# A change to a kernel

A Trainium2 kernel in raw Bass. Each change is traced through the code before it is run; then its result is given, and at the end why.

## The inputs

From the reference program:

~~~python
D_MODEL = 2048
BATCH = 1
SEQ = 256
DEPTH = 1
HEAD_DIM = 128
N_HEADS = 4
BRANCH_WIDTH = N_HEADS * HEAD_DIM
N_BRANCHES = 4
DIFF_DIM = HEAD_DIM // 2
IDX_HEADS = 16
IDX_DIM = 64
TOPK_MAX = 256
DILATED_CONFIGS = ((128, 1), (512, 4), (2048, 16))
N_BUCKETS = 32
MAX_DISTANCE = 2048
BLOCK_Q = 128
RMS_EPS = 1e-6
N_BIAS_HEADS = 3 * N_HEADS
QKV_COLS = 3 * BRANCH_WIDTH
IN_SIZES = (N_BRANCHES * BRANCH_WIDTH, N_BRANCHES * D_MODEL, QKV_COLS, IDX_HEADS * IDX_DIM,
            IDX_DIM, IDX_HEADS, QKV_COLS, N_HEADS, QKV_COLS, QKV_COLS)
IN_OFFSETS = tuple(int(o) for o in np.cumsum(IN_SIZES)[:-1])
N_IN = int(sum(IN_SIZES))
MIX_WIDTH = D_MODEL
GROUP_WIDTH = MIX_WIDTH // 4
N_HEADS_PER_MIXER = GROUP_WIDTH // HEAD_DIM
CHUNK = 128
SHORT_CONV = 3
CONFORMER_CONV = 31
POOL_WINDOWS = (2, 4, 8, 16)
POOL_GROUP = GROUP_WIDTH // len(POOL_WINDOWS)
D_FF = ((8 * D_MODEL // 3 + 255) // 256) * 256
PLE_DIM = 256
EPS = 1e-6
A_COLS = 2 * GROUP_WIDTH
def setup_inputs(seed=0):
    out = dict(first_inputs(seed))
    for name, value in second_inputs(seed + 1).items():
        if name != "x":
            out[name + "_2"] = value
    return out
def setup_inputs(seed=0):
    import zlib
    import numpy as np
    out = dict(_drawn_inputs(seed))
    spreads = {}
    factors = {'diff_lk1': 5.892,
     'diff_lq2': 6.225,
     'diff_subln_w': 3.534,
     'sgu_ln_g_2': 6.134,
     'sgu_ln_b_2': 33.152,
     'sgu_b_2': 4.474,
     'cf_conv_b_2': 5.005,
     'cf_ln_g_2': 3.726,
     'cf_ln_b_2': 8.0,
     'norm_ple_g_2': 34.9,
     'pool_scale_2': 3.158,
     'norm_ffn_g_2': 3.449}
    for name, (base, spread) in spreads.items():
        noise = np.random.default_rng([zlib.crc32(name.encode()), seed]).standard_normal(out[name].shape)
        drawn = base * np.exp(spread * noise) if base else spread * noise
        out[name] = jnp.asarray(drawn.astype(out[name].dtype))
    for name, factor in factors.items():
        out[name] = (out[name] * factor).astype(out[name].dtype)
    return out
~~~

## The kernel

This version passes the check below. Parts that the changes do not touch are left out, as marked.

~~~python
from contextlib import ExitStack
import numpy as np
import concourse.bass as bass
from concourse import mybir
F32 = mybir.dt.float32
F32R = mybir.dt.float32r
I32 = mybir.dt.int32
ACT = mybir.ActivationFunctionType
ALU = mybir.AluOpType
AX = mybir.AxisListType
NEG = -1.0e30
TAKEN = -3.0e38
EPS = 1e-6
R = 5
H = 4
AHEAD = 3
WARM = 5
CHUNK = 7
UNIT = 2048
GELU = float(0.044715 * np.sqrt(2 / np.pi))
WIDE, NARROW = slice(0, 256), slice(256, 384)
# ... lines 22 to 32 left out
class Group:
    def __init__(self, number, name, kind, W, cols, parts, first):
        self.number, self.name, self.kind, self.W, self.cols, self.parts = number, name, kind, W, cols, parts
        self.first, self.last = first, first + len(parts) - 1
        self.by_act = name[0] in ("narrow", "qi", "v", "q", "gate", "v2", "scc", "proj", "ple")
# ... lines 38 to 40 left out
def plan(A):
    groups, units = [], []
    def group(name, kind, W, cols, parts):
        g = Group(len(groups), name, kind, W, cols, parts, len(units))
        groups.append(g)
# ... lines 46 to 54 stand in the diff
        group(("q", i), "T", w_in, base, K16)
        group(("k", i), "T", w_in, base + 512, K16)
    for f in range(4):
        for b in range(4):
            group(("gate", 4 * f + b), "N", w_in, 2048 + 2048 * b + 512 * f, K16)
            group(("branch", 4 * f + b), "N", A["w_branch"][0, b], 512 * f, [[(k, 4 * b + k) for k in range(4)]])
    for f in range(4):
        group(("out", f), "N", A["w_out"][0], 512 * f, K16)
    for h in range(2):
        group(("cf", h), "T", w_in2, (2560 + 256 * h, 3072 + 256 * h), K16)
    group(("v2", 0), "N", w_in2, 512, K16)
    for name, col in (("u2", 0), ("zd", 3584), ("scc", 2048), ("sch", 1024), ("bg", 1536)):
        group((name, 0), "T", w_in2, col, K16)
    for f in range(4):
        group(("out2", f), "N", A["w_out_2"][0], 512 * f, [K16[q] for q in MIX_ORDER])
    def down(js, turn):
        for f in range(4):
            group(("down", 4 * turn + f), "N", A["w_down_2"][0], 512 * f,
                  [[(4 * j + k, 4 * (j % 4) + k) for k in range(4)] for j in js])
    for j in range(11):
        group(("fg", j), "N", A["w_gate_2"][0], 512 * j, K16)
        if j in (4, 8):
            down(range(j - 4, j), j // 4 - 1)
        group(("fu", j), "N", A["w_up_2"][0], 512 * j, K16)
    for f in range(4):
        group(("proj", f), "N", A["w_ple_proj_2"][0], 512 * f, [[(0, 0), (1, 1)]])
    down((8, 9, 10), 2)
    for f in range(4):
        group(("ple", f), "N", A["w_ple_gate_2"][0], 512 * f, K16)
# ... lines 84 to 88 left out
def build_hybrid(nc, A, C, out, scratch):
    with ExitStack() as ctx:
        def sem(name):
            return ctx.enter_context(nc.semaphore(name))
        def sb(name, shape, dt=F32, where=None):
            return (where or ctx).enter_context(nc.sbuf_tensor(name, shape, dt))
        hi = [sb(f"hi{i}", [128, UNIT], F32R) for i in range(H)]
        raw, lo = [], []
        for i in range(R):
            with ExitStack() as here:
                raw.append(sb(f"raw{i}", [128, UNIT], F32, here))
            lo.append(sb(f"lo{i}", [128, UNIT], F32R))
        XH = sb("XH", [128, 16, 256], F32R)
        XL = sb("XL", [128, 16, 256], F32R)
        YH = sb("YH", [128, 16, 256], F32R)
        YL = sb("YL", [128, 16, 256], F32R)
        ID = sb("ID", [128, 128])
# ... lines 106 to 116 left out
        with ExitStack() as p1:
            X0 = sb("X0", [128, 2, 2048], F32, p1)
# ... lines 119 to 185 left out
        psA = ctx.enter_context(nc.psum_tensor("psA", [128, 2, 1024], F32))
        psB = ctx.enter_context(nc.psum_tensor("psB", [128, 2, 1024], F32))
# ... lines 188 to 191 left out
        quads = [c4(x) for x in (psA[:, 0, :], psA[:, 1, :], psB[:, 0, :], psB[:, 1, :])]
        SPREAD = psB[:, 1, 0:64].rearrange("p (t c) -> p t c", t=2)
        FB, ssp, NW, rx, w0 = small(4), small(4), small(16), small(2), small(2)
# ... lines 195 to 201 left out
        r1, sr, v2, w2_, rr_, hr2, r2h, hr3, r5 = [small(2) for _ in range(9)]
        gm, gv, gy, gw = small(8), small(8), small(8), small(8)
        FC = small(64)
        WI2 = WI.rearrange("p (t c) -> p t c", t=2)
# ... lines 206 to 211 stand in the diff
        id_landed, vr_landed, rb_landed, oh_landed, fc_landed = [sem(n + "_landed") for n in ("id", "vr", "rb", "oh", "fc")]
        rb_filled, zeros_made, squares_made, rx_made = sem("rb_filled"), sem("zeros_made"), sem("squares_made"), sem("rx_made")
        rd_made, rx_spread, rx_copied, ki_made = sem("rd_made"), sem("rx_spread"), sem("rx_copied"), sem("ki_made")
        nw_turned, nw_made, x_turned, xh_made, xl_made = [sem(n) for n in ("nw_turned", "nw_made", "x_turned", "xh_made", "xl_made")]
        vec_turned, vec_made, sub_made = sem("vec_turned"), sem("vec_made"), sem("sub_made")
        bias_dotted, bias_made, bias_out, bt_landed = [sem(n) for n in ("bias_dotted", "bias_made", "bias_out", "bt_landed")]
        z_tanh = sem("z_tanh")
        spread_done, wi_made, ff_made = sem("spread_done"), sem("wi_made"), sem("ff_made")
        lam_dot, lam_exp = sem("lam_dot"), sem("lam_exp")
        index_dotted, relu_made, index_added = sem("index_dotted"), sem("relu_made"), sem("index_added")
        softlog_made, ls_made, cum_dotted, cq_made = [sem(n) for n in ("softlog_made", "ls_made", "cum_dotted", "cq_made")]
        lsb_made, cum2_dotted, nm_made = sem("lsb_made"), sem("cum2_dotted"), sem("nm_made")
        logits_dotted, logits_read, max_made, exp_made = [sem(n) for n in ("logits_dotted", "logits_read", "max_made", "exp_made")]
        probs_turned, probs_copied, comb_made = sem("probs_turned"), sem("probs_copied"), sem("comb_made")
        values_dotted, heads_read, subsq_made, diff_scaled = [sem(n) for n in ("values_dotted", "heads_read", "subsq_made", "diff_scaled")]
        flip_turned, flip_high, flip_low = sem("flip_turned"), sem("flip_high"), sem("flip_low")
        merged_made, fw_landed = sem("merged_made"), sem("fw_landed")
        xr_landed = [sem(f"xr_landed{i}") for i in range(4)]
        ss1_made, h_made, ss2_made, ss3_made, ss4_made, ss5_made = [sem(n) for n in (
            "ss1_made", "h_made", "ss2_made", "ss3_made", "ss4_made", "ss5_made")]
        srd_made, sb_dotted, sb_made = sem("srd_made"), sem("sb_dotted"), sem("sb_made")
        ln_landed, bs_landed, pw_landed, sw_landed = [sem(n + "_landed") for n in ("ln", "bs", "pw", "sw")]
        sw_turned, sw_made = sem("sw_turned"), sem("sw_made")
        cf_tanh, conv_taps, cm_dotted, cm_made, ca_centered, cv_squared = [sem(n) for n in (
            "cf_tanh", "conv_taps", "cm_dotted", "cm_made", "ca_centered", "cv_squared")]
        var_dotted, ca_normed, cn_tanh, cn_made = [sem(n) for n in ("var_dotted", "ca_normed", "cn_tanh", "cn_made")]
        gelu_sq, gelu_in, gelu_th = sem("gelu_sq"), sem("gelu_in"), sem("gelu_th")
        sgu_mean, sgu_sq, sgu_scale, sgu_norm, sgu_v_made = [sem(n) for n in (
            "sgu_mean", "sgu_sq", "sgu_scale", "sgu_norm", "sgu_v_made")]
        spatial_dotted, sgu_made, pool_ready, pool_dotted = [sem(n) for n in (
            "spatial_dotted", "sgu_made", "pool_ready", "pool_dotted")]
        mix_high, mix_low, short_taps = sem("mix_high"), sem("mix_low"), sem("short_taps")
        ffn_scales, p_landed, p_turned, ph_made, pt_made = [sem(n) for n in (
            "ffn_scales", "p_landed", "p_turned", "ph_made", "pt_made")]
        fg_tanh, ple_scale, ple_tanh, ple_sum, fg_landed = [sem(n) for n in (
            "fg_tanh", "ple_scale", "ple_tanh", "ple_sum", "fg_landed")]
        r5_made, scaled_act, scaled_dve, out_stored = [sem(n) for n in ("r5_made", "scaled_act", "scaled_dve", "out_stored")]
        groups, units = plan(A)
        n_units = len(units)
# ... lines 251 to 257 stand in the diff
        def done(name):
            return named[name].last + 1
# ... lines 260 to 270 stand in the diff
        TURN3 = {347 + 3 * f: f for f in range(4)}
        TURNH = {named[("fu", j)].last + 2: j for j in range(11)}
        TAPS = [(j, c) for j in range(31) for c in range(2)]
        CONV = {177 + 9 * h + i: (h, TAPS[2 + CHUNK * i if i else 0:2 + CHUNK * i + CHUNK]) for h in range(2) for i in range(9)}
# ... lines 275 to 288 left out
        def vec(name):
            return A[name].rearrange("a (r c) -> (a r) c", c=128)
        def cols(f):
            return X[:, :, 512 * f:512 * f + 512]
        def scale_cols(gcol, f):
            return [VC[:, gcol + 4 * f + k:gcol + 4 * f + k + 1] for k in range(4)]
# ... lines 295 to 305 stand in the diff
                places = [(g.cols, 512)] if isinstance(g.cols, int) else [(c, 256) for c in g.cols or ()]
                if g.kind == "narrow":
                    places = [(12800, 80), (14416, 4)]
                width = sum(n for _, n in places)
                dst = raw[slot][:, 0:nk * width].rearrange("p (k n) -> p k n", k=nk)
                if u >= R:
                    e.wait_ge(unit_done, u - R + 1)
                at = 0
                for c, n in places:
                    e.dma_start(dst[:, :, at:at + n], w[:, :, c:c + n]).then_inc(raw_landed[slot], 16)
# ... lines 316 to 320 left out
        def gpsimd_program(e):
            for dst, src in ((VR[0:16, :], vec("norm_w")), (VR[16:32, :], vec("norm_mix_g_2")),
# ... lines 323 to 325 left out
                             (VR[80:81, :], A["diff_subln_w"]),
                             (VR[81:93, :], A["sc_conv_w_2"].rearrange("a j (r c) -> (a j r) c", c=128)),
                             (CR[:, :], A["cf_conv_w_2"].rearrange("a j (r c) -> (a j r) c", c=128)),
# ... lines 329 to 331 left out
            e.dma_start(RB[0:32, :], A["rel_bias"]).then_inc(rb_landed, 16)
            for dst, src in ((OH[0:33, :, :], C["c_oh"]), (CM[:, :], C["c_cm"]), (FB, rows(A["fox_b_f"], 4)),
                             (LQ[:, 0:64], rows(A["diff_lq1"], 64)), (LQ[:, 64:128], rows(A["diff_lk1"], 64)),
                             (LQ[:, 128:192], rows(A["diff_lq2"], 64)), (LQ[:, 192:256], rows(A["diff_lk2"], 64))):
# ... lines 336 to 343 left out
            for f in range(4):
                e.dma_start(cols(f), xv[:, :, 512 * f:512 * f + 512]).then_inc(xr_landed[f], 16)
                if f == 0:
                    e.dma_start(FW[:, :], rows(A["final_norm_w"], 2048)).then_inc(fw_landed, 16)
            e.wait_ge(unit_done, done(("out", 3)))
            e.wait_ge(srd_made, 1)
            e.dma_start(LG[:, 0, :], rows(A["sgu_ln_g_2"], 512)).then_inc(ln_landed, 16)
            e.dma_start(LG[:, 1, :], rows(A["sgu_ln_b_2"], 512)).then_inc(ln_landed, 16)
            e.dma_start(BS[:, :], A["sgu_b_2"].rearrange("a h t -> a (h t)")).then_inc(bs_landed, 16)
            e.dma_start(PW[:, :, :], A["pool_w_2"][0].rearrange("g c d -> c g d")).then_inc(pw_landed, 16)
            e.dma_start(B[:, 1, 0:512].rearrange("p (h s) -> p h s", h=4),
                        A["sgu_w_2"][0].rearrange("h t s -> t h s")).then_inc(sw_landed, 16)
            e.wait_ge(unit_done, done(("out2", 3)))
            e.dma_start(PP[:, :, :], A["p_2"][0, 0].rearrange("(t p) c -> p t c", p=128)).then_inc(p_landed, 16)
            e.wait_ge(unit_done, done(("down", 11)))
            e.dma_start(FG[:, :], rows(A["final_norm_g_2"], 2048)).then_inc(fg_landed, 16)
        def tensor_program(e):
# ... lines 361 to 364 left out
            def operand(name):
# ... lines 366 to 371 left out
                return XH, XL
            def await_operand(g, i):
                name, n = g.name
                if name == "narrow":
                    e.wait_ge(xl_made, 2 * i + 2)
                elif name in ("qi", "z", "v", "q", "k", "gate"):
                    e.wait_ge(xl_made, i + 1)
# ... lines 379 to 392 left out
                else:
                    e.wait_ge(flip_low, THIRD + i + 1)
            def unit(u):
                g, i = units[u]
# ... lines 397 to 403 stand in the diff
                    e.wait_ge(bank_act if before.by_act else bank_dve, before.freed)
# ... lines 405 to 410 stand in the diff
                    elif g.kind == "N":
                        c = slice(512 * j, 512 * j + 512)
                        for t in range(2):
                            s = slice(128 * t, 128 * t + 128)
                            x = three(ps[:, 512 * t:512 * t + 512], (AH[:, kb, s], AL[:, kb, s]), (hh[:, c], ll[:, c]), first, last)
                    else:
                        for c in range(4):
                            s = slice(512 * j + 128 * c, 512 * j + 128 * c + 128)
                            x = three(ps[:, 256 * c:256 * c + 256], (hh[:, s], ll[:, s]), (AH[:, kb, :], AL[:, kb, :]),
                                      first and c % 2 == 0, last)
                x.then_inc(unit_done, 1)
            def flip(src, pair):
                ps = c4(psB[:, pair, :])
                for k in range(4):
# ... lines 425 to 442 stand in the diff
                e.transpose(psB[:, 1, 0:93], VR[:, :], ID[0:93, 0:93])
                e.transpose(psB[:, 1, 512:636], CR[:, :], ID[0:124, 0:124]).then_inc(vec_turned, 1)
            def biases():
                e.wait_ge(rb_landed, 16)
# ... lines 447 to 450 left out
            def spread():
                e.wait_ge(bank_act, freed(("narrow", 0)))
                e.wait_ge(bias_made, 1)
                e.wait_ge(vec_made, 1)
                for t in range(2):
                    e.transpose(SPREAD[:, t, 0:20], KI[64:84, 128 * t:128 * t + 128], ID[64:84, 64:84])
                e.matmul(psB[64:128, 0, 0:256], ID[0:64, 0:64], KI[0:64, :], start=True, stop=True).then_inc(spread_done, 1)
# ... lines 458 to 482 left out
            def attend(b, i):
                h = value_of(b, i)
                if h is not None:
                    n, hs = HEAD0[b] + h, slice(128 * h, 128 * h + 128)
# ... lines 487 to 500 left out
                if turn:
# ... lines 502 to 509 left out
                    for c in range(3):
                        x = e.transpose(PT[:, 128 * c:128 * c + 128], PB[:, src, 128 * c:128 * c + 128], ID[:, :])
# ... lines 512 to 552 left out
                        x = e.matmul(o, ONE[0:1, :], BS[0:1, 128 * h:128 * h + 128], start=False, stop=True)
                x.then_inc(spatial_dotted, 1)
            def channel_sum(dst, src, counted):
                for c in range(4):
# ... lines 557 to 573 stand in the diff
                if u in ATTEND:
                    attend(*ATTEND[u])
                if u in ATTENDED:
                    attended(ATTENDED[u])
# ... lines 578 to 586 left out
                if u == 175:
                    e.wait_ge(sw_landed, 16)
                    e.wait_ge(sb_made, 1)
                    for h in range(4):
                        x = e.transpose(psB[:, 0, 128 * h:128 * h + 128], B[:, 1, 128 * h:128 * h + 128], ID[:, :])
# ... lines 592 to 610 left out
                if u == 221:
# ... lines 612 to 614 left out
                    for k in range(2):
                        for t in range(2):
                            x = e.transpose(ps[:, k, 128 * t:128 * t + 128], PP[:, t, 128 * k:128 * k + 128], ID[:, :])
# ... lines 618 to 624 left out
                    e.wait_ge(bank_dve, freed(("down", 8 + TURN3[u])))
                    turn_h(THIRD + TURN3[u], TURN3[u])
            e.wait_ge(zeros_made, 1)
            for _ in range(WARM):
# ... lines 629 to 635 stand in the diff
                if u == 193:
                    spatial()
        def scalar_program(e):
            steps = [0]
# ... lines 640 to 643 left out
            def split(u):
                g, i = units[u]
                m = 672 if g.kind == "narrow" else 512 * len(g.parts[i])
                e.wait_ge(raw_landed[u % R], landed[u])
# ... lines 648 to 653 stand in the diff
                if isinstance(scale, float):
                    e.activation(dst, ps, ACT.Copy, scale=scale).then_inc(flip_high, 1)
                else:
                    for k in range(4):
                        x = e.activation(dst[:, k, :], ps[:, k, :], ACT.Copy, scale=scale[k])
                    x.then_inc(flip_high, 1)
            def squares(f, src, dst, made):
                fs = slice(512 * f, 512 * f + 512)
# ... lines 662 to 665 left out
            def input_squares(half):
                for t in range(2):
                    n = 2 * half + t
                    e.wait_ge(x_landed[2 * t + half], 16)
                    if n:
# ... lines 671 to 683 stand in the diff
                    hs = slice(128 * h, 128 * h + 128)
                    e.wait_ge(values_dotted, HEAD0[b] + h + 1)
                    if h == 0:
                        e.wait_ge(flip_turned, 2)
                    for t in range(2):
                        ob = OB[:, 128 * t:128 * t + 128]
                        e.activation(YN[:, t, hs], ob, ACT.Copy)
# ... lines 691 to 694 left out
                if turn:
# ... lines 696 to 700 left out
                    e.activation(PS[:, h % 2, :], PT, ACT.Copy).then_inc(probs_copied, 1)
# ... lines 702 to 726 left out
                e.wait_ge(gelu_in, n)
                e.activation(t, t, ACT.Tanh, scale=GELU).then_inc(gelu_th, 1)
            def part_high(src, block, scale):
                e.activation(YH[:, 4 * block:4 * block + 4, :], src, ACT.Copy, scale=scale).then_inc(mix_high, 1)
# ... lines 731 to 753 stand in the diff
                    e.wait_ge(index_dotted, h + 1)
# ... lines 755 to 766 stand in the diff
                    attend(*ATTEND[u])
                if u in ATTENDED:
                    b = ATTENDED[u]
                    if b == 2:
# ... lines 771 to 775 left out
                if u == 172:
                    e.wait_ge(sb_dotted, 1)
                    e.activation(SB[:, :], psB[:, 0, 0:256], ACT.Copy).then_inc(sb_made, 1)
                if u in TURN1:
                    f = TURN1[u]
                    high(FIRST + f, XH[:, 4 * f:4 * f + 4, :], 1, scale_cols(16, f))
                if u in (176, 185):
                    h = (176, 185).index(u)
                    cs = slice(2 * h, 2 * h + 2)
# ... lines 785 to 812 left out
                if u == 196:
                    e.wait_ge(cm_dotted, 1)
                    e.activation(ST[:, 0, :], psB[:, 0, 0:256], ACT.Copy, scale=1.0 / 512).then_inc(cm_made, 1)
                    e.wait_ge(ca_centered, 1)
                    e.activation(CB[:, :, :], CA[:, :, :], ACT.Square).then_inc(cv_squared, 1)
                if u == 197:
                    e.wait_ge(pool_dotted, 1)
                    for g in range(4):
                        x = e.activation(YH[:, 12 + g, :], c4(psB[:, 1, :])[:, g, :], ACT.Copy, scale=VC[:, 76 + g:77 + g])
# ... lines 822 to 831 left out
                if u in TURN2:
                    f = TURN2[u]
                    high(SECOND + f, XH[:, 4 * f:4 * f + 4, :], 1, scale_cols(32, f))
                if u == 221:
                    e.wait_ge(p_turned, 1)
                    e.activation(PH[:, :, :], psB[:, 0, 0:512].rearrange("p (k t) -> p k t", k=2), ACT.Copy).then_inc(ph_made, 1)
# ... lines 838 to 840 left out
                if u in TURN3:
                    f = TURN3[u]
                    high(THIRD + f, XH[:, 4 * f:4 * f + 4, :], 1, scale_cols(48, f))
            def post(g):
                name, n = g.name
                ps = bank(g)
                def take(dst):
                    e.wait_ge(unit_done, g.last + 1)
                    e.activation(dst, ps, ACT.Copy).then_inc(bank_act, 1)
                if name == "narrow":
                    e.wait_ge(unit_done, g.last + 1)
                    e.activation(KI[0:84, :], ps[0:84, 0:256], ACT.Copy).then_inc(bank_act, 1)
# ... lines 853 to 862 left out
                elif name == "v":
# ... lines 864 to 866 left out
                    e.activation(V2[:, n % 2, 0, :], ps[:, 0:512], ACT.Copy, scale=rx[:, 0:1])
                    e.activation(V2[:, n % 2, 1, :], ps[:, 512:1024], ACT.Copy, scale=rx[:, 1:2]).then_inc(bank_act, 1)
# ... lines 869 to 886 left out
                elif name == "v2":
                    e.wait_ge(unit_done, g.last + 1)
                    e.wait_ge(srd_made, 1)
                    e.activation(B[:, 0, 0:512], ps[:, 0:512], ACT.Copy, scale=sr[:, 0:1])
                    e.activation(B[:, 0, 512:1024], ps[:, 512:1024], ACT.Copy, scale=sr[:, 1:2]).then_inc(bank_act, 1)
# ... lines 892 to 910 left out
                elif name == "proj":
                    e.wait_ge(unit_done, g.last + 1)
                    e.activation(PJ[:, :, 512 * n:512 * n + 512], ps.rearrange("p (t n) -> p t n", t=2), ACT.Copy).then_inc(bank_act, 1)
                elif name == "ple":
                    fs = slice(512 * n, 512 * n + 512)
# ... lines 916 to 924 left out
                    finish(e.activation(JK, X[:, 0, fs], ACT.Square, accum_out=ss5[:, n:n + 1]))
                    e.wait_ge(ple_sum, 2 * n + 2)
                    e.activation(JK, X[:, 1, fs], ACT.Square, accum_out=ss5[:, 4 + n:5 + n]).then_inc(ss5_made, 1)
            e.dma_start(ID[:, :], C["c_id"]).then_inc(id_landed, 16)
# ... lines 929 to 944 stand in the diff
                    post(g)
            e.wait_ge(r5_made, 1)
            e.activation(PJ[:, 0, 0:1024], PJ[:, 0, 0:1024], ACT.Copy, scale=r5[:, 0:1]).then_inc(scaled_act, 1)
            e.wait_ge(scaled_act, 1)
            e.dma_start(outv[:, 0, 0:1024], PJ[:, 0, 0:1024]).then_inc(out_stored, 16)
        def vector_program(e):
# ... lines 951 to 972 left out
            def split(u):
                g, i = units[u]
                m = 672 if g.kind == "narrow" else 512 * len(g.parts[i])
                e.wait_ge(hi_made, u + 1)
                e.tensor_tensor(lo[u % R][:, 0:m], raw[u % R][:, 0:m], hi[u % H][:, 0:m].bitcast(F32),
                                ALU.subtract).then_inc(lo_made, 1)
            def low(n, dst, dstH, pair, scale):
                ps, dH = c4(psB[:, pair, :]), dstH.bitcast(F32)
                e.wait_ge(flip_high, n + 1)
                if isinstance(scale, float):
                    e.scalar_tensor_tensor(out=dst, in0=ps, scalar=scale, in1=dH, op0=ALU.mult,
                                           op1=ALU.subtract).then_inc(flip_low, 1)
                else:
                    for k in range(4):
                        x = e.scalar_tensor_tensor(out=dst[:, k, :], in0=ps[:, k, :], scalar=scale[k], in1=dH[:, k, :],
                                                   op0=ALU.mult, op1=ALU.subtract)
                    x.then_inc(flip_low, 1)
            def input_scales():
# ... lines 991 to 994 left out
                for t in range(2):
                    x = e.tensor_scalar(RD[:, 128 * t:128 * t + 128], ID[:, :], rx[:, t:t + 1], None, ALU.mult)
                x.then_inc(rd_made, 1)
                finish(e.tensor_tensor(rw, rx, rx, ALU.mult))
                e.tensor_scalar(rw, rw, 1.0 / 32, None, ALU.mult)
                e.tensor_scalar(rq, rx, 128 ** -0.5, None, ALU.mult)
                e.tensor_scalar(rd, rx, 64 ** -0.5, None, ALU.mult)
# ... lines 1002 to 1015 stand in the diff
                e.wait_ge(oh_landed, 7 * 16)
                e.wait_ge(bias_dotted, 1)
                finish(e.tensor_tensor(w, q4[:, :, 0, :], q4[:, :, 1, :], ALU.mult))
                e.tensor_reduce(s2, w, AX.X, ALU.add).then_inc(lam_dot, 1)
                e.wait_ge(lam_exp, 1)
                finish(e.scalar_tensor_tensor(out=lam, in0=pr[:, 1:2], scalar=-0.2, in1=pr[:, 0:1],
                                              op0=ALU.add, op1=ALU.subtract))
# ... lines 1023 to 1039 left out
            def forget_head(h):
# ... lines 1041 to 1047 left out
                e.scalar_tensor_tensor(out=NM[:, h, 0:256], in0=L[i][:, 0:256], scalar=cq[:, 4 + h:5 + h],
                                       in1=rev(CM[:, :], 255, 256), op0=ALU.subtract, op1=ALU.subtract)
                e.scalar_tensor_tensor(out=NM[:, h, 256:384], in0=L[i][:, 0:128], scalar=cq[:, h:h + 1],
                                       in1=rev(CM[:, :], 127, 128), op0=ALU.subtract, op1=ALU.subtract).then_inc(nm_made, 1)
            def attend(b, i):
                h = value_of(b, i)
                if h is not None and b != 2:
                    hs, z = slice(128 * h, 128 * h + 128), Z2[:, b % 2]
# ... lines 1056 to 1082 left out
                if i < len(jobs(b)):
# ... lines 1084 to 1089 left out
                    if b == 1:
                        e.wait_ge(nm_made, 4)
                        e.scalar_tensor_tensor(out=LB[:, k, WIDE], in0=L[k][:, WIDE], scalar=scale[:, 1:2], in1=NM[:, h, WIDE],
                                               op0=ALU.mult, op1=ALU.subtract)
                        e.scalar_tensor_tensor(out=LB[:, k, NARROW], in0=L[k][:, NARROW], scalar=scale[:, 0:1],
                                               in1=NM[:, h, NARROW], op0=ALU.mult, op1=ALU.subtract).then_inc(logits_read, 1)
# ... lines 1096 to 1107 left out
            def diff_norm():
# ... lines 1109 to 1116 left out
                for t in range(2):
                    for h in range(4):
                        hs = slice(128 * h, 128 * h + 128)
# ... lines 1120 to 1122 left out
            def mix_scales():
# ... lines 1124 to 1134 left out
                for t in range(2):
                    x = e.tensor_scalar(ST[:, 0, 128 * t:128 * t + 128], ID[:, :], sr[:, t:t + 1], None, ALU.mult)
                x.then_inc(srd_made, 1)
            def conv_start(h):
                cs = slice(2 * h, 2 * h + 2)
# ... lines 1140 to 1159 left out
            def part_low(src, block, scale, n):
                e.wait_ge(mix_high, n)
                e.scalar_tensor_tensor(out=YL[:, 4 * block:4 * block + 4, :], in0=src, scalar=scale,
                                       in1=YH[:, 4 * block:4 * block + 4, :].bitcast(F32), op0=ALU.mult,
                                       op1=ALU.subtract).then_inc(mix_low, 1)
# ... lines 1165 to 1170 left out
            def pool_means():
# ... lines 1172 to 1176 left out
                for g, (S, n) in enumerate(((P1, 2), (P2, 4), (P1, 8), (P2, 16))):
                    finish(e.tensor_tensor(S[:, g, 16:32], S[:, g, 16:32], FC[:, 16 * g:16 * g + 16], ALU.mult))
                    x = e.scalar_tensor_tensor(out=w4[:, g, :], in0=S[:, g, 16:272], scalar=1.0 / n, in1=PA[:, g, 16:272],
                                               op0=ALU.mult, op1=ALU.subtract)
                x.then_inc(pool_ready, 1)
# ... lines 1182 to 1192 stand in the diff
                        x = e.scalar_tensor_tensor(out=FF[:, 4 * t:4 * t + 4], in0=SPREAD[:, t, 16:20], scalar=rx[:, t:t + 1],
                                                   in1=FB, op0=ALU.mult, op1=ALU.add)
# ... lines 1195 to 1216 stand in the diff
                    attend(*ATTEND[u])
                if u == 70:
                    diff_norm()
                if u in ATTENDED:
                    b = ATTENDED[u]
                    bs = slice(4 * b, 4 * b + 4)
# ... lines 1223 to 1232 left out
                if u in TURN1:
                    f = TURN1[u]
                    low(FIRST + f, XL[:, 4 * f:4 * f + 4, :], XH[:, 4 * f:4 * f + 4, :], 1, scale_cols(16, f))
# ... lines 1236 to 1271 left out
                if u == 196:
                    e.wait_ge(cm_made, 1)
                    e.tensor_tensor(CA[:, :, :], CA[:, :, :], over(ST[:, 0, :], 4), ALU.subtract).then_inc(ca_centered, 1)
                if u == 197:
                    e.wait_ge(mix_high, 2)
                    for g in range(4):
                        x = e.scalar_tensor_tensor(out=YL[:, 12 + g, :], in0=c4(psB[:, 1, :])[:, g, :], scalar=VC[:, 76 + g:77 + g],
                                                   in1=YH[:, 12 + g, :].bitcast(F32), op0=ALU.mult, op1=ALU.subtract)
# ... lines 1280 to 1308 left out
                if u in TURN2:
                    f = TURN2[u]
                    low(SECOND + f, XL[:, 4 * f:4 * f + 4, :], XH[:, 4 * f:4 * f + 4, :], 1, scale_cols(32, f))
# ... lines 1312 to 1318 left out
                if u == 221:
                    e.wait_ge(ph_made, 1)
                    e.tensor_tensor(PL[:, :, :], psB[:, 0, 0:512].rearrange("p (k t) -> p k t", k=2), PH[:, :, :].bitcast(F32),
                                    ALU.subtract).then_inc(pt_made, 1)
                if u in TURNH:
                    j = TURNH[u]
                    js = slice(4 * (j % 4), 4 * (j % 4) + 4)
                    low(HIDDEN + j, YL[:, js, :], YH[:, js, :], 1, 1.0)
                if u in TURN3:
                    f = TURN3[u]
                    low(THIRD + f, XL[:, 4 * f:4 * f + 4, :], XH[:, 4 * f:4 * f + 4, :], 1, scale_cols(48, f))
# ... lines 1330 to 1335 left out
            def post(g):
# ... lines 1337 to 1361 left out
                elif name == "out":
                    e.wait_ge(unit_done, g.last + 1)
                    e.wait_ge(xr_landed[n], 16)
                    e.tensor_tensor(cols(n), cols(n), ps.rearrange("p (t n) -> p t n", t=2), ALU.add).then_inc(bank_dve, 1)
                    e.wait_ge(ss1_made, n + 1)
                    e.wait_ge(fw_landed, 16)
                    e.tensor_tensor(cols(n), cols(n), over(FW[:, 512 * n:512 * n + 512], 2), ALU.mult).then_inc(h_made, 1)
                elif name == "cf":
                    cs = slice(2 * n, 2 * n + 2)
# ... lines 1371 to 1395 left out
                elif name == "out2":
                    e.wait_ge(unit_done, g.last + 1)
                    for t in range(2):
                        c = slice(512 * n, 512 * n + 512)
# ... lines 1400 to 1415 left out
                elif name == "down":
# ... lines 1417 to 1419 left out
                    e.tensor_tensor(cols(f), cols(f), ps.rearrange("p (t n) -> p t n", t=2), ALU.add).then_inc(bank_dve, 1)
                elif name == "ple":
                    fs = slice(512 * n, 512 * n + 512)
# ... lines 1423 to 1430 left out
                                               op1=ALU.add).then_inc(ple_sum, 1)
                    e.wait_ge(ple_sum, 2 * n + 2)
                    e.wait_ge(fg_landed, 16)
                    finish(e.tensor_tensor(PJ[:, :, fs], cols(n), over(FG[:, fs], 2), ALU.mult))
# ... lines 1435 to 1447 stand in the diff
                    post(g)
            e.wait_ge(ss5_made, 4)
            row_sums(ss5, v2)
            mean_eps(v2, 2048)
# ... lines 1452 to 1470 left out
def _constants():
# ... lines 1472 to 1477 left out
    for n in range(384):
        if d[n] < 0 or d[n] > 255:
            oh[32, :, n] = NEG
            continue
# ... lines 1482 to 1495 left out
_INS = ["x", "norm_w", "w_in", "fox_b_f", "diff_lq1", "diff_lk1", "diff_lq2", "diff_lk2", "diff_subln_w", "w_branch",
# ... lines 1497 to 1500 left out
def kernel(**inputs):
# ... lines 1502 to 1507 left out
    for name in _INS:
        a = _np.ascontiguousarray(inputs[name])
        arrays[f"in_{name}_dram"] = a
        ins[name] = nc.dram_tensor(f"in_{name}_dram", a.shape, _mybir.dt.from_np(a.dtype), kind="ExternalInput").ap()
    for name, a in _constants().items():
        arrays[f"in_{name}_dram"] = a
        consts[name] = nc.dram_tensor(f"in_{name}_dram", a.shape, _mybir.dt.float32, kind="ExternalInput").ap()
    out = nc.dram_tensor("out_0_dram", (1, 256, 2048), _mybir.dt.float32, kind="ExternalOutput").ap()
    scratch = nc.dram_tensor("scratch_dram", (12, 384), _mybir.dt.float32, kind="Internal").ap()
# ... lines 1517 to 1519 left out
~~~

## The check

Each version is built for the chip and then run in the instruction-level simulator with its race detector on. The run must end, and the outputs must be finite and agree with the reference within bounds. A version can fail by a data race, a semaphore race, a deadlock, NaN or inf, wrong values, a read of memory that it has not written, or a refusal by the build. The simulator fills memory that was never written with NaN and refuses most reads of bytes that still belong to an earlier tile.

## Change 1, to the kernel above

~~~diff
--- before.py
+++ after.py
@@ -46,9 +46,9 @@
         for i in range(len(parts)):
             units.append((g, i))
     w_in, w_in2 = A["w_in"][0], A["w_in_2"][0]
-    group(("narrow", 0), "narrow", w_in, None, [[(8 * q + k, 8 * q + k) for k in range(8)] for q in range(2)])
     group(("qi", 0), "T", w_in, 11776, K16)
     group(("qi", 1), "T", w_in, 12288, K16)
+    group(("narrow", 0), "narrow", w_in, None, [[(8 * q + k, 8 * q + k) for k in range(8)] for q in range(2)])
     for i, base in enumerate((10240, 12880, 14420, 15956)):
         group(("z", i), "N", w_in, 512 * i, K16)
         group(("v", i), "N", w_in, base + 1024, K16)
@@ -206,6 +206,8 @@
         ls2 = ls.rearrange("p (t c) -> p t c", t=2)
         raw_landed = [sem(f"raw_landed{i}") for i in range(R)]
         hi_made, lo_made, unit_done = sem("hi_made"), sem("lo_made"), sem("unit_done")
+        first_landed = [sem(f"first_landed{i}") for i in range(4)]
+        first_high, first_low = sem("first_high"), sem("first_low")
         bank_act, bank_dve = sem("bank_act"), sem("bank_dve")
         act_step, dve_step = sem("act_step"), sem("dve_step")
         x_landed = [sem(f"x_landed{i}") for i in range(4)]
@@ -251,7 +253,7 @@
         named = {g.name: g for g in groups}
         landed, total_landed = [], [0] * R
         for u, (g, _) in enumerate(units):
-            total_landed[u % R] += 32 if g.kind == "narrow" or not isinstance(g.cols, (int, type(None))) else 16
+            total_landed[u % R] += 0 if u == 0 else 32 if g.kind == "narrow" or not isinstance(g.cols, (int, type(None))) else 16
             landed.append(total_landed[u % R])
         def freed(name):
             return named[name].freed
@@ -260,11 +262,11 @@
         def bank(g):
             return psA[:, g.number % 2, :]
         MERGED, FIRST, SECOND, HIDDEN, THIRD = 4, 8, 12, 16, 27
-        HEADS = {11 + n: (2 * n, 2 * n + 1) for n in range(8)}
-        TOPK = {20 + n: (2 * n, 2 * n + 1) for n in range(4)}
-        FORGET = {26 + h: h for h in range(4)}
-        ATTEND = {s + i: (b, i) for b, s, n in ((0, 31, 6), (1, 43, 6), (2, 59, 11), (3, 75, 6)) for i in range(n)}
-        ATTENDED = {37: 0, 49: 1, 71: 2, 81: 3}
+        HEADS = {12 + n: (2 * n, 2 * n + 1) for n in range(8)}
+        TOPK = {21 + n: (2 * n, 2 * n + 1) for n in range(4)}
+        FORGET = {27 + h: h for h in range(4)}
+        ATTEND = {s + i: (b, i) for b, s, n in ((0, 32, 6), (1, 43, 6), (2, 59, 11), (3, 75, 6)) for i in range(n)}
+        ATTENDED = {38: 0, 49: 1, 71: 2, 81: 3}
         MERGE = {95 + 20 * f: f for f in range(4)}
         TURN1 = {160 + 4 * f: f for f in range(4)}
         TURN2 = {208 + 4 * f: f for f in range(4)}
@@ -295,11 +297,19 @@
         outv = out[0].rearrange("(t p) n -> p t n", p=128)
         xv = A["x"][0].rearrange("(t p) n -> p t n", p=128)
         def sync_program(e):
-            for c in range(2):
+            def input_half(c):
                 for t in range(2):
                     s = slice(1024 * c, 1024 * c + 1024)
                     e.dma_start(X0[:, t, s], A["x"][0, 128 * t:128 * t + 128, s]).then_inc(x_landed[2 * t + c], 16)
+            input_half(0)
+            w = A["w_in"][0].rearrange("(k p) n -> p k n", p=128)
+            for k in range(4):
+                e.dma_start(raw[0][:, 512 * k:512 * k + 512], w[:, k, 11776:12288]).then_inc(first_landed[k], 16)
             for u, (g, i) in enumerate(units):
+                if u == 0:
+                    continue
+                if u == 2:
+                    input_half(1)
                 slot, part = u % R, g.parts[i]
                 k0, nk = part[0][0], len(part)
                 w = g.W.rearrange("(k p) n -> p k n", p=128)[:, k0:k0 + nk, :]
@@ -397,7 +407,8 @@
                 hh, ll, ps = hi[u % H], lo[u % R], bank(g)
                 AH, AL = operand(g.name[0])
                 part = g.parts[i]
-                e.wait_ge(lo_made, u + 1)
+                if u:
+                    e.wait_ge(lo_made, u + 1)
                 await_operand(g, i)
                 if i == 0 and g.number >= 2:
                     before = groups[g.number - 2]
@@ -405,6 +416,10 @@
                 for j, (_, kb) in enumerate(part):
                     first = i == 0 and j == 0
                     last = i == len(g.parts) - 1 and j == len(part) - 1
+                    if u == 0 and j < 3:
+                        e.wait_ge(first_low, j + 1)
+                    elif u == 0:
+                        e.wait_ge(lo_made, 1)
                     if g.kind == "narrow":
                         c = slice(84 * j, 84 * j + 84)
                         x = three(ps[0:84, 0:256], (hh[:, c], ll[:, c]), (AH[:, kb, :], AL[:, kb, :]), first, last)
@@ -425,18 +440,17 @@
                     for t in range(2):
                         x = e.transpose(ps[:, k, 128 * t:128 * t + 128], src(t, k), ID[:, :])
                 x.then_inc(flip_turned, 1)
-            def turn_x():
-                for half in range(2):
-                    for t in range(2):
-                        e.wait_ge(x_landed[2 * t + half], 16)
-                        for f in (2 * half, 2 * half + 1):
-                            if f == 3 and t == 0:
-                                e.wait_ge(nw_made, 1)
-                            for k in range(4):
-                                c = 512 * f + 128 * k
-                                x = e.transpose(quads[f][:, k, 128 * t:128 * t + 128], X0[:, t, c:c + 128], ID[:, :])
-                            if t == 1:
-                                x.then_inc(x_turned, 1)
+            def turn_x(half):
+                for t in range(2):
+                    e.wait_ge(x_landed[2 * t + half], 16)
+                    for f in (2 * half, 2 * half + 1):
+                        if f == 3 and t == 0:
+                            e.wait_ge(nw_made, 1)
+                        for k in range(4):
+                            c = 512 * f + 128 * k
+                            x = e.transpose(quads[f][:, k, 128 * t:128 * t + 128], X0[:, t, c:c + 128], ID[:, :])
+                        if t == 1:
+                            x.then_inc(x_turned, 1)
             def vectors():
                 e.wait_ge(vr_landed, 12 * 16)
                 e.wait_ge(xl_made, 4)
@@ -557,17 +571,20 @@
                     x = e.matmul(dst, ONE, src[:, c, :], start=c == 0, stop=c == 3)
                 x.then_inc(counted, 1)
             def side(u):
-                if u == 2:
+                if u == 1:
+                    turn_x(1)
+                if u == 6:
                     vectors()
                     e.wait_ge(rd_made, 1)
                     e.wait_ge(xl_made, 3)
                     e.matmul(psB[:, 0, 0:256], ONE, RD[:, :], start=True, stop=True).then_inc(rx_spread, 1)
-                if u == 3:
+                if u == 7:
                     biases()
+                if u == 11:
                     spread()
                 for h in HEADS.get(u, ()):
                     index_head(h)
-                if u == 25:
+                if u == 26:
                     forget_sums()
                 if u in FORGET:
                     forget_head(FORGET[u])
@@ -629,7 +646,7 @@
                 e.matmul(psA[:, 0, 0:256], QI[:, 0, 0:128], QI[:, 0, :], start=True, stop=True)
             e.wait_ge(id_landed, 32)
             e.transpose(psB[:, 1, 1008:1024], VN[:, :], ID[0:16, 0:16]).then_inc(nw_turned, 1)
-            turn_x()
+            turn_x(0)
             for u in range(n_units):
                 side(u)
                 unit(u)
@@ -648,6 +665,11 @@
                 if u >= H:
                     e.wait_ge(unit_done, u - H + 1)
                 e.activation(hi[u % H][:, 0:m], raw[u % R][:, 0:m], ACT.Copy).then_inc(hi_made, 1)
+            def first_split():
+                for k in range(4):
+                    s = slice(512 * k, 512 * k + 512)
+                    e.wait_ge(first_landed[k], 16)
+                    e.activation(hi[0][:, s], raw[0][:, s], ACT.Copy).then_inc(first_high if k < 3 else hi_made, 1)
             def high(n, dst, pair, scale):
                 ps = c4(psB[:, pair, :])
                 e.wait_ge(flip_turned, n + 1)
@@ -671,13 +693,12 @@
                         e.wait_ge(squares_made, n)
                     e.activation(flat(YN[:, :, :]), X0[:, t, 1024 * half:1024 * half + 1024], ACT.Square,
                                  accum_out=ssp[:, 2 * t + half:2 * t + half + 1]).then_inc(squares_made, 1)
-            def turn_x(half):
-                for f in (2 * half, 2 * half + 1):
-                    e.wait_ge(x_turned, f + 1)
-                    for k in range(4):
-                        c = 4 * f + k
-                        x = e.activation(XH[:, c, :], quads[f][:, k, :], ACT.Copy, scale=NW[:, c:c + 1])
-                    x.then_inc(xh_made, 1)
+            def turn_x(f):
+                e.wait_ge(x_turned, f + 1)
+                for k in range(4):
+                    c = 4 * f + k
+                    x = e.activation(XH[:, c, :], quads[f][:, k, :], ACT.Copy, scale=NW[:, c:c + 1])
+                x.then_inc(xh_made, 1)
             def attend(b, i):
                 h = value_of(b, i)
                 if h is not None and b == 2:
@@ -731,23 +752,29 @@
             def side(u):
                 z8, t8 = [B[:, n, :].rearrange("p (g d) -> p g d", g=8) for n in (0, 1)]
                 if u == 1:
-                    input_squares(1)
-                if u == 2:
+                    turn_x(2)
+                    split(2)
+                    turn_x(3)
+                    split(3)
+                if u in (2, 3):
+                    input_squares(u - 2)
+                if u == 6:
                     e.wait_ge(vec_turned, 1)
                     e.activation(VC[:, :], psB[:, 1, 0:93], ACT.Copy)
                     e.activation(CW[:, :], psB[:, 1, 512:636], ACT.Copy, scale=0.5).then_inc(vec_made, 1)
                     e.wait_ge(rx_spread, 1)
                     e.activation(RX[:, :], psB[:, 0, 0:256], ACT.Copy).then_inc(rx_copied, 1)
-                if u == 3:
+                if u == 7:
                     e.wait_ge(bias_dotted, 1)
                     e.activation(G[0:8, 0, :], psB[0:8, 0, 0:384], ACT.Copy)
                     e.activation(G[0:4, 1, :], psB[0:4, 0, 512:896], ACT.Copy).then_inc(bias_made, 1)
+                if u == 11:
                     e.wait_ge(spread_done, 1)
                     e.activation(KI[64:128, :], psB[64:128, 0, 0:256], ACT.Copy)
                     e.wait_ge(rx_made, 1)
                     e.activation(WI2[:, 0, :], SPREAD[:, 0, 0:16], ACT.Copy, scale=rw[:, 0:1])
                     e.activation(WI2[:, 1, :], SPREAD[:, 1, 0:16], ACT.Copy, scale=rw[:, 1:2]).then_inc(wi_made, 1)
-                if u == 4:
+                if u == 8:
                     e.wait_ge(lam_dot, 1)
                     e.activation(pr, s2, ACT.Exp).then_inc(lam_exp, 1)
                 for h in HEADS.get(u, ()):
@@ -755,12 +782,12 @@
                     if h >= 2:
                         e.wait_ge(index_added, h - 1)
                     e.activation(PS[:, h % 2, :], L[h % 2], ACT.Relu).then_inc(relu_made, 1)
-                if u == 24:
+                if u == 25:
                     e.wait_ge(ff_made, 1)
                     finish(e.activation(ex, FF, ACT.Abs))
                     finish(e.activation(ex, ex, ACT.Exp, scale=-1.0))
                     e.activation(ex, ex, ACT.Ln, bias=1.0).then_inc(softlog_made, 1)
-                if u == 25:
+                if u == 26:
                     e.wait_ge(cum_dotted, 1)
                     e.activation(cq, OB[:, 0:8], ACT.Copy).then_inc(cq_made, 1)
                 if u in ATTEND:
@@ -929,16 +956,14 @@
             e.dma_start(VN[:, :], vec("norm_w")).then_inc(id_landed, 16)
             e.wait_ge(nw_turned, 1)
             e.activation(NW, psB[:, 1, 1008:1024], ACT.Copy).then_inc(nw_made, 1)
-            input_squares(0)
             e.wait_ge(nw_made, 1)
             turn_x(0)
-            split(0)
+            first_split()
             turn_x(1)
             split(1)
-            split(2)
             for u in range(n_units):
                 side(u)
-                if u + AHEAD < n_units:
+                if 0 < u < n_units - AHEAD:
                     split(u + AHEAD)
                 g, i = units[u]
                 if u == g.last:
@@ -1002,14 +1027,22 @@
                 e.tensor_copy(rback[:, 0:1], rx[:, 1:2])
                 e.tensor_copy(rback[:, 1:2], rx[:, 0:1])
                 e.tensor_scalar(rh, rx, 0.5, None, ALU.mult).then_inc(rx_made, 1)
-            def turn_x(half):
-                for f in (2 * half, 2 * half + 1):
-                    e.wait_ge(xh_made, f + 1)
-                    for k in range(4):
-                        c = 4 * f + k
-                        x = e.scalar_tensor_tensor(out=XL[:, c, :], in0=quads[f][:, k, :], scalar=NW[:, c:c + 1],
-                                                   in1=XH[:, c, :].bitcast(F32), op0=ALU.mult, op1=ALU.subtract)
-                    x.then_inc(xl_made, 1)
+            def first_split():
+                for k in range(4):
+                    s = slice(512 * k, 512 * k + 512)
+                    if k < 3:
+                        e.wait_ge(first_high, k + 1)
+                    else:
+                        e.wait_ge(hi_made, 1)
+                    e.tensor_tensor(lo[0][:, s], raw[0][:, s], hi[0][:, s].bitcast(F32),
+                                    ALU.subtract).then_inc(first_low if k < 3 else lo_made, 1)
+            def turn_x(f):
+                e.wait_ge(xh_made, f + 1)
+                for k in range(4):
+                    c = 4 * f + k
+                    x = e.scalar_tensor_tensor(out=XL[:, c, :], in0=quads[f][:, k, :], scalar=NW[:, c:c + 1],
+                                               in1=XH[:, c, :].bitcast(F32), op0=ALU.mult, op1=ALU.subtract)
+                x.then_inc(xl_made, 1)
             def lambda_dots():
                 q4 = LQ.rearrange("p (c x d) -> p c x d", c=2, x=2)
                 w = LB[:, 0, 0:128].rearrange("p (c d) -> p c d", c=2)
@@ -1182,11 +1215,16 @@
             def side(u):
                 z2 = B[:, 0, :].rearrange("p (t n) -> p t n", t=2)
                 if u == 1:
+                    turn_x(2)
+                    split(2)
+                    turn_x(3)
+                    split(3)
+                if u == 4:
                     input_scales()
-                if u == 2:
+                if u == 6:
                     e.wait_ge(vec_made, 1)
                     e.tensor_scalar(SUB, VC[:, 80:81], 0.4, None, ALU.mult).then_inc(sub_made, 1)
-                if u == 3:
+                if u == 11:
                     e.wait_ge(wi_made, 1)
                     e.wait_ge(oh_landed, 7 * 16)
                     for t in range(2):
@@ -1195,22 +1233,22 @@
                     x.then_inc(ff_made, 1)
                     e.wait_ge(rx_copied, 1)
                     e.tensor_tensor(KI[:, :], KI[:, :], RX[:, :], ALU.mult).then_inc(ki_made, 1)
-                if u == 4:
+                if u == 8:
                     lambda_dots()
                 for h in HEADS.get(u, ()):
                     index_head(h)
-                if u == 19:
+                if u == 20:
                     e.wait_ge(index_added, 16)
                     finish(e.tensor_tensor(SC[:, WIDE], SC[:, WIDE], rev(CM[:, :], 255, 256), ALU.add))
                     finish(e.tensor_tensor(SC[:, NARROW], SC[:, NARROW], rev(CM[:, :], 127, 128), ALU.add))
                 for _ in TOPK.get(u, ()):
                     take_best()
-                if u == 24:
+                if u == 25:
                     finish(e.tensor_scalar(SC[:, :], SC[:, :], -2.0e38, NEG, ALU.is_gt, ALU.mult))
                     e.wait_ge(softlog_made, 1)
                     e.scalar_tensor_tensor(out=ls, in0=FF, scalar=0.0, in1=ex, op0=ALU.min, op1=ALU.subtract).then_inc(ls_made, 1)
                 if u in FORGET:
-                    if u == 26:
+                    if u == 27:
                         e.wait_ge(ls_made, 1)
                     forget_head(FORGET[u])
                 if u in ATTEND:
@@ -1435,13 +1473,12 @@
             e.memset(RB[:, :], 1.0).then_inc(rb_filled, 1)
             e.memset(QI[:, 0:4, :], 0.0).then_inc(zeros_made, 1)
             turn_x(0)
-            split(0)
+            first_split()
             turn_x(1)
             split(1)
-            split(2)
             for u in range(n_units):
                 side(u)
-                if u + AHEAD < n_units:
+                if 0 < u < n_units - AHEAD:
                     split(u + AHEAD)
                 g, i = units[u]
                 if u == g.last:
~~~

### Trace

1. Hunks in order.
- Group list: `narrow` moves behind `qi` 0 and 1.
- Six new semaphores: `first_landed[0..3]`, `first_high`, `first_low`.
- `total_landed`: unit 0 adds 0 to `raw_landed[0]`.
- `HEADS`, `TOPK`, `FORGET` and branch 0 of `ATTEND`/`ATTENDED` shift by one.
- Sync queue: x half 0, four chunk loads into `raw[0]`, unit 1, x half 1, then unit 2 onward.
- PE `unit`: unit 0 waits per chunk.
- PE `turn_x(half)`: half 1 goes to `side(1)`; `vectors` 2→6, `biases` 3→7, `spread` 3→11, `forget_sums` 25→26.
- ACT: `first_split`, per-f `turn_x`, squares at 2 and 3, other sides moved, splits started differently.
- DVE: mirror of ACT; `input_scales` 1→4, lambda 4→8, FF and KI 3→11, mask 20, threshold 25.

2. Numbering. qi0 is units 0-3, qi1 is 4-7, narrow is 8-9, z0 is 10-13. The first ten units stay ten, so k0 still ends at 25 and every later constant (43, 59, 75, 95, 160 ...) keeps its meaning. Groups: qi0 number 0 in `psA[:,0]`, qi1 number 1 in `psA[:,1]`, narrow number 2 in `psA[:,0]`, z0 number 3, v0 number 4. All three of the first are `by_act`; in post order their bank_act counts are 1, 2, 3. The lines that compute `freed` are left out; its printed uses go by name or group object, so the order follows the list.

3. Does the landing count of slot 0 still match? `0 if u == 0 else 32 if ... else 16` gives landed[0]=0. Unit 5 (qi1, integer cols) gives 16, and its DMA is the first to increment `raw_landed[0]`. Unit 8, narrow, has two places in slot 3: 16 from unit 3 plus 32 is 48, two increments on one semaphore, waited at the full total. Unit 9, slot 4: 16+32=48. Counts agree.

4. Chunk path of unit 0. Chunk k sits at 512k, loaded from `w[:, k, 11776:12288]`, the same columns a whole unit would place there. ACT waits `first_landed[k]` at 16, each with its own semaphore, so the mixing of two in-flight DMAs that the Trainium skill's DMA page warns of cannot occur. ACT writes `hi[0]` chunk k and increments first_high to 1, 2, 3, then hi_made to 1. DVE waits first_high 1, 2, 3, then hi_made 1. raw and lo share bytes (`raw` leaves its stack before `lo` is allocated), so DVE's write destroys raw chunk k; ACT's read of that chunk completed before its increment. PE waits first_low 1, 2, 3, then lo_made 1, and reads `hh[:, 512*j + 128*c ...]` only inside chunk j. Closed by `e.wait_ge(first_low, j + 1)`.

5. Are all splits issued once and in order? ACT: first, 1, then at u=1 side 2, 3 and loop 4; at u=2, 5; at u=3, 6. The last is n_units-1. DVE has the same list. hi_made reaches u+1 at split u. hi slot 0 is reused by split(4), which waits unit_done 1. Slot raw[0] is reloaded for unit 5 after unit_done 1.

6. PSUM under x turning. Half 0 writes quads 0 and 1 (`psA`). Unit 0 writes `psA[:,0]`: it waits xl_made 1, which follows xh_made 1, so both readers have left. qi1 starts at unit 4 in `psA[:,1]`, and its own wait on xl_made is only for 1. Is quad 1 free? Unit 1 waited xl_made 2 earlier on the same PE queue, so it is. Half 1 writes quads 2 and 3 in `psB`. The NW columns at `psB[:,1,1008:1024]` are in quad 3; `if f == 3 and t == 0` waits nw_made. ACT reads quad 2 at x_turned 3 while PE writes quad 3: other banks. DVE follows ACT one quad behind, also other banks.

7. Startup cycle check. PE `side(1)` waits x_landed[1] and [3]; sync issues these after the unit 1 load with no wait in front. PE then runs unit 1 on lo_made 2 and xl_made 2, both from the preambles. ACT `side(1)` waits x_turned 3 and 4, from PE `side(1)`. Split(4) waits unit_done 1, already reached. Unit 2 needs lo_made 3 and xl_made 3; DVE gives them in `side(1)`. Unit 3 needs xl_made 4. No loop.

8. Squares and scales. ACT writes squares at u=2 (half 0) and u=3 (half 1), squares_made 1..4. DVE `input_scales` at u=4 comes after split(6), whose hi is made at ACT u=3 behind the squares. PE `side(6)` waits rd_made, ACT `side(6)` waits vec_turned and rx_spread: PE to ACT, with DVE u=4 ahead. Splits through 8 precede ACT `side(6)`, so PE reaches `side(6)`. Does anything need rx sooner? The qi post lines are left out. `rw` is made as rx*rx/32, which carries the qi scale into WI, so the printed arithmetic asks no rx there. First printed use of `rx` in a post is v0 at u=17.

9. psB at 6 and 7. `vectors` waits xl_made 4, so quads 2 and 3 have been read. The ONE×RD product and then `biases` keep their old relative order; the wait lines inside `biases` are left out, unchanged. ACT `side(7)` makes bias_made. Lambda at 8: DVE waits bias_dotted from PE 7, ACT 8 waits lam_dot, DVE then waits lam_exp. ACT has already done split(10) at u=7, so DVE reaches its `side(8)`. No circle.

10. KI. Narrow posts at ACT u=9, `KI[0:84]`, bank_act 3. PE `spread` at 11 waits `freed(("narrow", 0))`, bias_made and vec_made. PE has finished unit 9 by then, so the post can run. ACT `side(11)` waits spread_done before overwriting `KI[64:128]`, then rx_made, then WI. DVE `side(11)` waits wi_made before reading SPREAD, so ACT and DVE do not read that bank together. KI is multiplied last, ki_made 1. Index heads begin at 12, after all of this in each program. Their lines are left out on PE; ki_made follows every reader of SPREAD and of `psB[64:128,0]`.

11. Heads 12-19, mask at 20 on index_added 16, TOPK 21-24, threshold 25. ls_made at DVE 25, forget_sums at PE 26, cq at ACT 26, FORGET 27-30, attention 32-37, flips 38. Do later posts overtake branch 0? Logits run at 32-35. The q1 post is after unit 37 and waits unit_done 38. V2 is written at n%2, so v1 at 33 takes the other half. Z2 of parity 0 is next written by z2 after 45. Branch 1 starts at 43, after the flips.

12. X0 is released memory for later tensors whose list is left out. Its last reads are now PE `side(1)` and ACT u=3. A printed writer after that (V2 post at u=17) comes later in order. Hidden gpsimd waits cannot be judged. SBUF sizes are unchanged; six more semaphores bring about 136, under the 256 on the core, of which some are reserved.

13. Weighing. No fault appears in the printed lines. The riskiest new access is DVE's in-place write of `lo[0]` by chunk beside ACT and PE, closed by `first_high` and `first_low`; the next is half 1 of x being turned after unit 0, closed by xl_made and nw_made. What remains is hidden reuse of X0 bytes or a hidden wait in the qi post. The forecast is that the version passes.

Verdict before the run: it passes the check (chance of passing: 86 in 100).

### Result

The version passed the check. It also gave the right result on a Trainium2 chip.

## Why change 1 passed

A near version failed with a semaphore race:

~~~text
SemaphoreRace: Activation (I-824) waits for semaphore $100 raw_landed0 >= 16, which can be met by SP (I-54) (incremented it to 16) and also by SP (I-57) (incremented it to 64): on hardware the wait may pass after either.
~~~

From that version to this one:

~~~diff
--- before.py
+++ after.py
@@ -207,4 +207,5 @@
         raw_landed = [sem(f"raw_landed{i}") for i in range(R)]
         hi_made, lo_made, unit_done = sem("hi_made"), sem("lo_made"), sem("unit_done")
+        first_landed = [sem(f"first_landed{i}") for i in range(4)]
         first_high, first_low = sem("first_high"), sem("first_low")
         bank_act, bank_dve = sem("bank_act"), sem("bank_dve")
@@ -253,5 +254,5 @@
         landed, total_landed = [], [0] * R
         for u, (g, _) in enumerate(units):
-            total_landed[u % R] += 64 if u == 0 else 32 if g.kind == "narrow" or not isinstance(g.cols, (int, type(None))) else 16
+            total_landed[u % R] += 0 if u == 0 else 32 if g.kind == "narrow" or not isinstance(g.cols, (int, type(None))) else 16
             landed.append(total_landed[u % R])
         def freed(name):
@@ -304,5 +305,5 @@
             w = A["w_in"][0].rearrange("(k p) n -> p k n", p=128)
             for k in range(4):
-                e.dma_start(raw[0][:, 512 * k:512 * k + 512], w[:, k, 11776:12288]).then_inc(raw_landed[0], 16)
+                e.dma_start(raw[0][:, 512 * k:512 * k + 512], w[:, k, 11776:12288]).then_inc(first_landed[k], 16)
             for u, (g, i) in enumerate(units):
                 if u == 0:
@@ -668,5 +669,5 @@
                 for k in range(4):
                     s = slice(512 * k, 512 * k + 512)
-                    e.wait_ge(raw_landed[0], 16 * k + 16)
+                    e.wait_ge(first_landed[k], 16)
                     e.activation(hi[0][:, s], raw[0][:, s], ACT.Copy).then_inc(first_high if k < 3 else hi_made, 1)
             def high(n, dst, pair, scale):
~~~

The place most easily broken is the load of unit 0, which is now four DMAs into `raw[0]` that ACT consumes one chunk at a time. In the near version all four incremented `raw_landed[0]`, and ACT waited `16 * k + 16`. The message names the first such wait: `raw_landed0 >= 16` can be met by SP I-54, which brought the count to 16, and by SP I-57, which brought it to 64. I-57 is likely the fourth chunk, since 4 × 16 = 64. Four DMAs were in flight on one semaphore, so a count of 16 did not say that chunk 0 had landed.

The Trainium skill's DMA page gives the rule: a DMA's 16 increments come from engines that finish independently, DMAs in flight on one semaphore can fill each other's count, and each in-flight slot needs its own.

The passing version follows it with `.then_inc(first_landed[k], 16)` and `e.wait_ge(first_landed[k], 16)`. Because unit 0 no longer touches `raw_landed[0]`, its total becomes `0 if u == 0`. Unit 5 is then the first to raise that semaphore, to 16, and its load is issued only behind `e.wait_ge(unit_done, u - R + 1)`.

The trace in hindsight. Step 4 decided it: one semaphore per chunk, so no mixed count; step 3 recounted `raw_landed` rightly (16 at unit 5, 48 at units 8 and 9). The near version's message bears step 4 out.

Step 8's "Splits through 8 precede ACT `side(6)`" holds: `split(u + AHEAD)` with AHEAD = 3 runs after `side(u)`, so splits through 5 + 3 = 8 do precede it.

Steps 2, 8, 9, 10 and 12 rested partly on left-out lines: how `freed` is computed, the qi post, the waits in `biases`, the index heads on PE, and which buffers reuse the bytes of X0. The pass settles these for the simulator, and the chip run gave the right result.

To carry over. When one load is split into several DMAs consumed piece by piece, check that each piece in flight has its own semaphore, or that every increment a wait does not count is ordered after that wait or after the increments it counted; and where the pieces have their own, that the running total of the old semaphore no longer counts them.
